# A change to a kernel

A Trainium2 kernel in Tile for eight cores. Each change is traced through the code before it is run; then its result is given, and at the end why.

## The inputs

From the reference program:

~~~python
D_MODEL = 1024
BATCH = 1
SEQ = 1024
DEPTH = 1
HEAD_DIM = 64
N_HEADS_MIX = 8
BRANCH_WIDTH = N_HEADS_MIX * HEAD_DIM
N_BRANCHES = 3
IDX_HEADS = 16
IDX_DIM = 64
TOPK_MAX = 256
Q_BLOCK = 128
D_FF = 4 * D_MODEL
LN_EPS = 1e-5
DEEPNORM_ALPHA = (2.0 * DEPTH) ** 0.25
DEEPNORM_BETA = (8.0 * DEPTH) ** -0.25
FORGET_BIAS_MEAN = 3.0
IN_SIZES = (
    BRANCH_WIDTH, BRANCH_WIDTH, BRANCH_WIDTH,
    IDX_HEADS * IDX_DIM, IDX_DIM, IDX_HEADS,
    BRANCH_WIDTH, BRANCH_WIDTH, BRANCH_WIDTH,
    N_HEADS_MIX,
    BRANCH_WIDTH, BRANCH_WIDTH, BRANCH_WIDTH,
    N_BRANCHES * D_MODEL,
)
V_SECTIONS = (2, 8, 12)
IN_COLS = sum(IN_SIZES)
kernel_name = 'hybrid_dsa_fox_stickbreak_gated_deepnorm'
_drawn_inputs = setup_float32
def setup_float32(seed: int = 0) -> dict:
    key = jax.random.key(0)
    ks = jax.random.split(key, 12)
    x = jax.random.normal(ks[0], (BATCH, SEQ, D_MODEL), jnp.float32)
    sec_keys = jax.random.split(ks[1], len(IN_SIZES))
    secs = []
    for i, size in enumerate(IN_SIZES):
        sc = D_MODEL ** -0.5 * (DEEPNORM_BETA if i in V_SECTIONS else 1.0)
        secs.append(jax.random.normal(sec_keys[i], (DEPTH, D_MODEL, size), jnp.float32) * sc)
    w_in = jnp.concatenate(secs, axis=-1)
    b_forget = FORGET_BIAS_MEAN + 0.5 * jax.random.normal(ks[2], (DEPTH, N_HEADS_MIX), jnp.float32)
    w_branch = jax.random.normal(ks[3], (DEPTH, N_BRANCHES, BRANCH_WIDTH, D_MODEL), jnp.float32) * (BRANCH_WIDTH ** -0.5 * DEEPNORM_BETA)
    w_out = jax.random.normal(ks[4], (DEPTH, D_MODEL, D_MODEL), jnp.float32) * (D_MODEL ** -0.5 * DEEPNORM_BETA)
    ln1_g = 1.0 + 0.05 * jax.random.normal(ks[5], (DEPTH, D_MODEL), jnp.float32)
    ln1_b = 0.02 * jax.random.normal(ks[6], (DEPTH, D_MODEL), jnp.float32)
    w_ff1 = jax.random.normal(ks[7], (DEPTH, D_MODEL, D_FF), jnp.float32) * (D_MODEL ** -0.5 * DEEPNORM_BETA)
    w_ff2 = jax.random.normal(ks[8], (DEPTH, D_FF, D_MODEL), jnp.float32) * (D_FF ** -0.5 * DEEPNORM_BETA)
    ln2_g = 1.0 + 0.05 * jax.random.normal(ks[9], (DEPTH, D_MODEL), jnp.float32)
    ln2_b = 0.02 * jax.random.normal(ks[10], (DEPTH, D_MODEL), jnp.float32)
    return {'x': x, 'w_in': w_in, 'b_forget': b_forget, 'w_branch': w_branch, 'w_out': w_out,
            'ln1_g': ln1_g, 'ln1_b': ln1_b, 'w_ff1': w_ff1, 'w_ff2': w_ff2,
            'ln2_g': ln2_g, 'ln2_b': ln2_b}
def setup_float32(seed=0):
    import zlib
    import numpy as np
    out = dict(_drawn_inputs(seed))
    spreads = {}
    factors = {'b_forget': 64.0, 'ln1_b': 2.736, 'ln2_b': 2.924}
    for name, (base, spread) in spreads.items():
        noise = np.random.default_rng([zlib.crc32(name.encode()), seed]).standard_normal(out[name].shape)
        drawn = base * np.exp(spread * noise) if base else spread * noise
        out[name] = __import__('jax').numpy.asarray(drawn.astype(out[name].dtype))
    for name, factor in factors.items():
        out[name] = (out[name] * factor).astype(out[name].dtype)
    return out
def setup_inputs():
    return {k: jnp.asarray(v).astype(jnp.bfloat16) for k, v in setup_float32(0).items()}
~~~

## The kernel

This version passes the check below.

~~~python
import concourse.bass as bass
from concourse import mybir
from concourse.replica_groups import get_cc_xor_peer_info
BF = mybir.dt.bfloat16
F32 = mybir.dt.float32
ACT = mybir.ActivationFunctionType
ALU = mybir.AluOpType
AX = mybir.AxisListType
ET = mybir.EngineType
NEG = -1.0e30
ALPHA = 2.0 ** 0.25
EPS = 1e-5
SCALE = 0.5 / ALPHA
N_BIS = 13
GROUPS = [list(range(8))]
def input_shard_spec():
    return {}
def kernel(tc, ins, outs):
    nc = tc.nc
    out = outs[0]
    x = ins["x"][0]
    w_in = ins["w_in"][0]
    w_branch = ins["w_branch"][0]
    pid = nc.partition_id()
    SYNC = mybir.DependencyInfo(mybir.DependencyClass.Sync, mybir.DependencyReason.DATA)
    dsp = bass.ds
    def wait_for(later, earlier):
        tc.add_manual_dep(later.ins, earlier.ins.name, SYNC, reason="prefetch order")
    from contextlib import ExitStack
    with ExitStack() as ctx:
        sb = ctx.enter_context(tc.sbuf_pool(name="sb", bufs=1))
        ps = ctx.enter_context(tc.psum_pool(name="ps", bufs=1))
        nc.scalar.preload_act_table_set("softplus")
        ctx.enter_context(tc.manual_schedule(engines={ET.PE, ET.DVE, ET.Activation}))
        def T(name, shape, dt=BF, tag=None, bufs=1):
            return sb.tile(list(shape), dt, name=name, tag=tag or name, bufs=bufs)
        def big(name):
            return ps.tile([128, 1024], F32, name=name, tag="pbig", bufs=1)
        def sm(name, shape=(128, 512), dt=F32):
            return ps.tile(list(shape), dt, name=name, tag="psm", bufs=6)
        def kslice(w, lo, n):
            return w[:, lo : lo + n].rearrange("(t p) c -> p t c", p=128)
        def headcols(base, n=64):
            return w_in[:, dsp(pid * n + base, n)].rearrange("(t p) c -> p t c", p=128)
        def exchange(dst, src, stream, gather=False):
            with tc.collective(replica_groups=GROUPS, shared_outs=[dst], sems=1, stream=stream) as cc:
                (recv,) = cc.sems
                if gather:
                    inc = cc.remote_dma_broadcast_einops(dst, src, remote_sem=recv, repeat="R p f -> S p R f")
                else:
                    inc = cc.remote_dma_broadcast_einops(dst, src, remote_sem=recv, rearrange="R p S f -> S p R f")
                cc.wait_inc(recv, inc, acquire=[dst])
        def mm(out_, lhsT, rhs, start, stop):
            return nc.tensor.matmul(out_, lhsT=lhsT, rhs=rhs, start=start, stop=stop, skip_group_check=True)
        wsm = T("wsm", [128, 8, 1112], tag="S3")
        WKI, WQK, WV, WG = 0, 128, 512, 728
        wqi = T("wqi", [128, 8, 128], tag="S1")
        xs = T("xs", [128, 8, 1024], tag="S4")
        for lo, n in ((0, 2), (2, 2), (4, 2), (6, 2)):
            nc.sync.dma_start(out=xs[:, lo : lo + n],
                              in_=x[lo * 128 : (lo + n) * 128].rearrange("(a p) c -> p a c", p=128))
            if lo == 0:
                nc.sync.dma_start(out=wqi[:], in_=headcols(1536, 128))
        nc.sync.dma_start(out=wsm[:, :, WKI : WKI + 64], in_=kslice(w_in, 2560, 64))
        nc.sync.dma_start(out=wsm[:, :, WV + 192 : WV + 200], in_=kslice(w_in, 4176, 8))
        nc.sync.dma_start(out=wsm[:, :, WV + 200 : WV + 216], in_=kslice(w_in, 2624, 16))
        for j, base in enumerate((1024, 3664, 5208)):
            nc.sync.dma_start(out=wsm[:, :, WV + 64 * j : WV + 64 * j + 64], in_=headcols(base))
        xown = T("xown", [128, 1024])
        xloads = []
        xloads.append(nc.sync.dma_start(out=xown[:], in_=x[dsp(pid * 128, 128), :]))
        for j, base in ((4, 4184), (5, 4696), (0, 0), (1, 512), (2, 2640), (3, 3152)):
            xloads.append(nc.sync.dma_start(out=wsm[:, :, WQK + 64 * j : WQK + 64 * j + 64], in_=headcols(base)))
        for j in range(3):
            xloads.append(nc.sync.dma_start(out=wsm[:, :, WG + 128 * j : WG + 128 * j + 128], in_=headcols(5720 + 1024 * j, 128)))
        gbl = T("gbl", [128, 2, 8])
        for j, nm in enumerate(("ln1_g", "ln1_b")):
            xloads.append(nc.sync.dma_start(out=gbl[:, j], in_=ins[nm][0].rearrange("(t p) -> p t", p=128)))
        bfb = T("bfb", [128, 8])
        xloads.append(nc.sync.dma_start(out=bfb[:], in_=ins["b_forget"][0].partition_broadcast(128)))
        def select(t_, op, fill, base, pattern, mult):
            nc.gpsimd.affine_select(out=t_, in_=t_, compare_op=op, fill=fill, base=base, pattern=pattern,
                                    channel_multiplier=mult)
        wz = T("wz", [128, 512])
        nc.vector.memset(wz[:], 0.0)
        identf = T("identf", [128, 128], F32)
        nc.gpsimd.memset(identf[:], 1.0)
        select(identf[:], ALU.is_equal, 0.0, 0, [[-1, 128]], 1)
        ident_ = T("ident", [128, 128])
        ident = ident_[:]
        caus = T("caus", [128, 1920], tag="H4")
        nc.vector.memset(caus[:, 0:1024], 0.0)
        nc.vector.memset(caus[:, 1024:1920], NEG)
        caus_i = nc.gpsimd.affine_select(out=caus[:, 896:1024], in_=caus[:, 896:1024], compare_op=ALU.is_ge, fill=NEG,
                                         base=0, pattern=[[-1, 128]], channel_multiplier=1)
        QF, KF, QA, KA, QS, KS = [T(n, [128, 1024]) for n in ("QF", "KF", "QA", "KA", "QS", "KS")]
        for t_ in (QA, KA):
            nc.vector.memset(t_[64:128], 0.0)
        for t_ in (QS, KS):
            for n in range(2):
                nc.scalar.copy(out=t_[64:128, 512 * n : 512 * n + 512], in_=wz[64:128])
        vall = T("vall", [128, 2, 8, 65])
        nc.vector.memset(vall[:, 0, :, 64:65], 1.0)
        nc.vector.tensor_copy(out=ident, in_=identf[:])
        def warm(k):
            wu = sm("wu")
            for _ in range(k):
                nc.tensor.matmul(wu[:], lhsT=wz[:, 0:128], rhs=wz[:], start=True, stop=True)
        warm(9)
        powt = T("powt", [128, N_BIS + 1], F32)
        for j in range(N_BIS + 1):
            nc.gpsimd.memset(powt[:, j : j + 1], 2.0 ** -(j + 1))
        io8 = T("io8", [128, 8], F32)
        for j in range(8):
            nc.gpsimd.memset(io8[:, j : j + 1], float(j + 1))
        slt = T("slt", [2, 8], F32)
        for h in range(8):
            nc.gpsimd.memset(slt[:, h : h + 1], 2.0 ** -(h + 1))
        for t_ in (QF, KF):
            nc.gpsimd.memset(t_[64:128], 0.0)
        nc.gpsimd.memset(QF[64:80], 1.0)
        nc.gpsimd.memset(KF[96:112], 1.0)
        kq = T("kq", [2, 2, 1024], tag="S6")
        kpb = T("kpb", [1, 1024], tag="nmo")
        for dst, pattern in ((kq[0:1, 0], [[8, 128], [0, 8]]), (kpb[:], [[0, 128], [1, 8]])):
            wait_for(nc.gpsimd.iota(dst, pattern=pattern, base=0, channel_multiplier=0,
                                    allow_small_or_imprecise_dtypes=True), caus_i)
        wait_for(nc.gpsimd.tensor_copy(out=kq[0:2, 1], in_=slt[:, dsp(pid, 1)].to_broadcast([2, 1024])), caus_i)
        ngD = T("ngD", [128, 512])
        nc.gpsimd.tensor_copy(out=ngD[:], in_=caus[:, 512:1024])
        xT = T("xT", [128, 8, 8, 128], tag="S2")
        def x_T(t):
            pt = sm("pt", (128, 1024), BF)
            for d in range(8):
                nc.tensor.transpose(pt[:, d * 128 : d * 128 + 128], xs[:, t, d * 128 : d * 128 + 128], ident)
            ptv = pt[:].rearrange("p (d s) -> p d s", d=8)
            nc.vector.tensor_copy(out=xT[:, t, 0:5], in_=ptv[:, 0:5])
            nc.scalar.copy(out=xT[:, t, 5:8], in_=ptv[:, 5:8])
        qis = T("qis", [128, 8, 128], tag="C3")
        qiT = T("qiT", [128, 8, 128], tag="A2")
        def qi_quarter(n):
            pq = sm("pqi", (128, 256))
            for d in range(8):
                mm(pq[:], wqi[:, d], xT[:, 2 * n : 2 * n + 2, d], d == 0, d == 7)
            nc.scalar.copy(out=qis[:, 2 * n : 2 * n + 2].rearrange("p a b -> p (a b)"), in_=pq[:])
        kio = T("kio", [128, 128], tag="kio")
        kiT = T("kiT", [128, 8, 128], tag="KIT")
        x_T(0)
        warm(1)
        x_T(1)
        warm(1)
        qi_quarter(0)
        for t in range(2, 8):
            x_T(t)
            if t == 5:
                qi_quarter(1)
        nc.vector.tensor_copy(out=wsm[:, :, WKI + 64 : WKI + 128], in_=wsm[:, :, WKI : WKI + 64])
        xoT = T("xoT", [128, 8, 128], tag="B2")
        nc.vector.tensor_copy(out=xoT[:].unsqueeze(1), in_=xT[:, dsp(pid, 1)])
        qi_quarter(2)
        qi_quarter(3)
        exchange(qiT[:], qis[:], "idx")
        pk = sm("pki", (128, 128))
        for d in range(8):
            nc.tensor.matmul(pk[:], lhsT=wsm[:, d, WKI : WKI + 128], rhs=xoT[:, d], start=d == 0, stop=d == 7)
        nc.vector.tensor_copy(out=kio[:], in_=pk[:])
        exchange(kiT[:], kio[:], "ki", gather=True)
        pw = sm("pw", (128, 16))
        for d in range(8):
            nc.tensor.matmul(pw[:], lhsT=xoT[:, d], rhs=wsm[:, d, WV + 200 : WV + 216], start=d == 0, stop=d == 7)
        wi = T("wi", [128, 16], F32)
        nc.vector.tensor_copy(out=wi[:], in_=pw[:])
        dg = T("dg", [128, 16, 128], tag="E4")
        for h in [h for h in range(16) if h // 2 not in (3, 6)]:
            (nc.vector if h < 6 else nc.gpsimd).tensor_scalar(out=dg[:, h], in0=ident, scalar1=wi[:, h : h + 1],
                                                              scalar2=None, op0=ALU.mult)
        va = T("va", [128, 8, 64])
        vf, vs = [vall[:, j] for j in range(2)]
        fw = T("fw", [128, 8, 8], F32)
        VAall = T("VAall", [128, 8, 512], tag="S4")
        def v_proj(t2):
            pv = sm("pv", (128, 400))
            for i in range(2):
                t = 2 * t2 + i
                for d in range(8):
                    ticks.append(mm(pv[:, 200 * i : 200 * i + 200], xT[:, t, d],
                                    wsm[:, d, WV : WV + 200], d == 0, d == 7))
            pvv = pv[:].rearrange("p (i c) -> p i c", i=2)
            ts = slice(2 * t2, 2 * t2 + 2)
            nc.scalar.copy(out=fw[:, ts], in_=pvv[:, :, 192:200])
            nc.scalar.copy(out=va[:, ts], in_=pvv[:, :, 0:64])
            for b_ in range(2):
                nc.scalar.copy(out=vall[:, b_, ts, 0:64], in_=pvv[:, :, 64 + 64 * b_ : 128 + 64 * b_])
        ticks = []
        st = T("st", [128, 16], F32)
        psc = [sm("psc%d" % n) for n in range(2)]
        pairs = [(0, hp) for hp in range(8)] + [(1, hp) for hp in (0, 3, 1, 2, 6, 4, 5, 7)]
        pooled = (3, 6, 9, 12)
        done = [0, 0]
        pool_adds = []
        rls = {}
        extrema = []
        def dots(i):
            n, hp = pairs[i]
            if i % 6 < 4:
                rl = T("rl", [128, 2, 512], tag="rl", bufs=4)
            else:
                rl = T("rl", [128, 2, 512], tag=("gt", "W8")[i % 2])
            rls[i] = rl
            two = i % 3 != 2
            p = None if two else big("pd")
            pds = [sm("pd%d" % o) for o in range(2)] if two else [p[:, 0:512], p[:, 512:1024]]
            for o in range(2):
                ticks.append(mm(pds[o][:] if two else pds[o], qiT[64 * o : 64 * o + 64, hp],
                                kiT[64 * o : 64 * o + 64, 4 * n : 4 * n + 4].rearrange("p a b -> p (a b)"), True, True))
            if two:
                if i in pooled:
                    for o in range(2):
                        nc.vector.tensor_scalar(out=rl[:, o], in0=pds[o][:], scalar1=0.0,
                                                scalar2=wi[:, 2 * hp + o : 2 * hp + o + 1], op0=ALU.max, op1=ALU.mult)
                    pool_adds.append(nc.gpsimd.tensor_tensor(out=rl[:, 0], in0=rl[:, 0], in1=rl[:, 1], op=ALU.add))
                    if extrema:
                        extrema.pop(0)()
                else:
                    on_act = i - 1 in pooled
                    if on_act:
                        nc.scalar.activation(out=rl[:, 0], in_=pds[0][:], func=ACT.Relu)
                    else:
                        nc.vector.tensor_scalar(out=rl[:, 0], in0=pds[0][:], scalar1=0.0, scalar2=None, op0=ALU.max)
                        if extrema:
                            extrema.pop(0)()
                    nc.scalar.activation(out=rl[:, 1], in_=pds[1][:], func=ACT.Relu)
            else:
                nc.scalar.activation(out=rl[:].rearrange("p a b -> p (a b)"), in_=p[:], func=ACT.Relu)
        def acc(i):
            n, hp = pairs[i]
            done[n] += 1
            parts = [(ident, 0)] if i in pooled else [(dg[:, 2 * hp + o], o) for o in range(2)]
            for w_, o in parts:
                mm(psc[n][:], w_, rls[i][:, o], done[n] == 1 and o == 0, done[n] == 8 and w_ is parts[-1][0])
            if done[n] == 8:
                for col, op in ((12 + n, ALU.min), (2 + n, ALU.max)):
                    extrema.append(lambda col=col, op=op: nc.vector.tensor_reduce(
                        out=st[:, col : col + 1], in_=psc[n][:], axis=AX.X, op=op))
        v_proj(0)
        for i in range(3):
            dots(i)
            if i == 0:
                dots0 = ticks[-1]
                for ld in xloads:
                    wait_for(ld, dots0)
        v_proj(1)
        for k in range(0, 16, 3):
            early = 3
            for i in range(k + 3, min(k + 3 + early, 16)):
                dots(i)
            for i in sorted(range(k, min(k + early, 16)), key=lambda i: i in pooled):
                acc(i)
        for e_ in extrema:
            e_()
        class _Later:
            def __getattr__(self, nm):
                def call(*a_, **k_):
                    i = getattr(nc.gpsimd, nm)(*a_, **k_)
                    wait_for(i, pool_adds[-1])
                    return i
                return call
        gp = _Later()
        def gsel(t_, op, fill_, base, pattern, mult):
            gp.affine_select(out=t_, in_=t_, compare_op=op, fill=fill_, base=base, pattern=pattern,
                             channel_multiplier=mult)
        ngT = T("ngT", [128, 128])
        ngTs = T("ngTs", [128, 128])
        gp.memset(ngT[:], 0.0)
        gp.memset(ngTs[:], 0.0)
        gsel(ngT[:], ALU.is_ge, NEG, 0, [[1, 128]], -1)
        gsel(ngTs[:], ALU.is_gt, NEG, 0, [[1, 128]], -1)
        ntri = T("ntri", [128, 128])
        gp.memset(ntri[:], -1.0)
        gsel(ntri[:], ALU.is_ge, 0.0, 0, [[-1, 128]], 1)
        utri = T("utri", [128, 128], F32)
        gp.memset(utri[:], 1.0)
        gsel(utri[:], ALU.is_ge, 0.0, 0, [[1, 128]], -1)
        onesf = T("onesf", [128, 128], F32)
        gp.memset(onesf[:], 1.0)
        nupp = T("nupp", [128, 128])
        gp.memset(nupp[:], -1.0)
        gsel(nupp[:], ALU.is_gt, 0.0, 0, [[1, 128]], -1)
        mone = T("mone", [128, 1], F32)
        gp.memset(mone[:], -1.0)
        blk = T("blk", [16, 2, 8])
        gp.memset(blk[:], 1.0)
        gsel(blk[:], ALU.is_equal, 0.0, 0, [[-8, 2], [-1, 8]], 1)
        blk2 = T("blk2", [128, 8])
        for p0 in (64, 96):
            gp.tensor_tensor(out=blk2[p0 : p0 + 16], in0=blk[:, 0], in1=blk[:, 1], op=ALU.add)
        nc.sync.dma_start(out=KA[80:81, :], in_=kq[0:1, 0])
        nc.sync.dma_start(out=KA[81:82, :], in_=kpb[0:1])
        nc.sync.dma_start(out=QA[80:82, :], in_=kq[0:2, 1])
        mhalf = T("mhalf", [128, 1], F32)
        gp.memset(mhalf[:], -0.5)
        for t2 in range(2, 4):
            v_proj(t2)
        exchange(VAall[:], va[:].rearrange("p a b -> p (a b)"), "va", gather=True)
        def headqk(j, qt, kt_, ns_=(0, 1)):
            for n in ns_:
                ns = slice(n * 512, n * 512 + 512)
                p = sm("pqk")
                for d in range(8):
                    ticks.append(mm(p[:], wsm[:, d, WQK + 128 * j : WQK + 128 * j + 128], xT[:, 4 * n : 4 * n + 4, d], d == 0, d == 7))
                nc.scalar.activation(out=qt[0:64, ns], in_=p[0:64], func=ACT.Copy, scale=0.125)
                nc.scalar.copy(out=kt_[0:64, ns], in_=p[64:128])
        headqk(2, QS, KS)
        QAo = T("QAo", [128, 8, 128], tag="B2")
        KAall = T("KAall", [128, 8, 1024], tag="S1")
        fb = T("fb", [128, 8, 8], F32)
        nc.gpsimd.tensor_tensor(out=fb[:], in0=fw[:], in1=bfb[:].unsqueeze(1).to_broadcast([128, 8, 8]), op=ALU.add)
        headqk(0, QA, KA)
        exchange(KAall[:], KA[:], "ka", gather=True)
        exchange(QAo[:], QA[:].rearrange("p (a b) -> p a b", a=8), "qa")
        sp = T("sp", [128, 8], F32)
        nc.scalar.activation(out=sp[:], in_=fb[:, :, dsp(pid, 1)].rearrange("p t o -> p (t o)"), func=ACT.Softplus,
                             scale=-1.0)
        pre = T("pre", [128, 8], F32)
        nc.gpsimd.memset(pre[:, 0:1], 0.0)
        for t in range(1, 8):
            nc.gpsimd.tensor_tensor(out=pre[:, t : t + 1], in0=pre[:, t - 1 : t], in1=sp[:, t - 1 : t], op=ALU.add)
        def rows_split(src, eng, nm):
            hb = T("hb" + nm, [128, 8])
            h16 = T("h16" + nm, [128, 16], F32)
            eng.tensor_copy(out=hb[:], in_=src)
            eng.tensor_copy(out=h16[:, 0:8], in_=hb[:])
            eng.tensor_tensor(out=h16[:, 8:16], in0=src, in1=hb[:], op=ALU.subtract)
            return h16
        def rows_T(h16):
            pT = sm("pT", (16, 128))
            nc.tensor.transpose(pT[:], h16[:], identf[:])
            return pT
        def rows_put(pT, dst, p0):
            rw = T("rw%d" % p0, [128, 128])
            nc.scalar.copy(out=rw[p0 : p0 + 16], in_=pT[:])
            for a in (0, 4):
                nc.gpsimd.tensor_tensor(out=dst[p0 : p0 + 16, 128 * a : 128 * a + 512].rearrange("p (a b) -> p a b", a=4),
                                        in0=rw[p0 : p0 + 16].unsqueeze(1).to_broadcast([16, 4, 128]),
                                        in1=blk2[p0 : p0 + 16, a : a + 4].unsqueeze(2).to_broadcast([16, 4, 128]), op=ALU.mult)
        lps = T("lps", [128, 12, 512], tag="S8")
        def stick_z(pz, c, kt, q0, last):
            diag = kt >= 4 * c
            mm(pz[:, q0:512], KS[:, kt * 128 : kt * 128 + 128], QS[:, 512 * c + q0 : 512 * c + 512], True,
               last and not diag)
            if diag:
                mm(pz[:, q0 : q0 + 128], ident, ngTs[:], False, last)
        def stick_sp(c, kts):
            for kt in kts:
                q0 = max(0, kt - 4 * c) * 128
                pz = sm("pzs")
                mm(pz[:, q0:512], KS[:, kt * 128 : kt * 128 + 128], QS[:, 512 * c + q0 : 512 * c + 512], True, True)
                nc.scalar.activation(out=lps[:, 4 * c + kt, q0:512], in_=pz[:, q0:512], func=ACT.Softplus)
                if kt >= 4 * c:
                    blk_ = lps[:, 4 * c + kt, q0 : q0 + 128]
                    nc.gpsimd.affine_select(out=blk_, in_=blk_, compare_op=ALU.is_gt, fill=0.0, base=0,
                                            pattern=[[1, 128]], channel_multiplier=-1)
        stick_sp(0, (3, 2, 1, 0))
        headqk(1, QF, KF, (0,))
        stick_sp(1, (7, 6, 5, 4))
        headqk(1, QF, KF, (1,))
        pc = sm("pc", (128, 8))
        nc.tensor.matmul(pc[:], lhsT=utri[:], rhs=sp[:], start=True, stop=False)
        nc.tensor.matmul(pc[:], lhsT=onesf[:], rhs=pre[:], start=False, stop=True)
        negc = T("negc", [128, 8], F32)
        nc.scalar.copy(out=negc[:], in_=pc[:])
        h16c = rows_split(negc[:], nc.gpsimd, "c")
        stick_sp(1, (3, 2, 1, 0))
        sc = T("sc", [128, 1024], F32, tag="F4")
        junk = T("junk", [128, 1024], tag="rl", bufs=4)
        cnt = T("cnt", [128, N_BIS], F32)
        cl = T("cl", [128, N_BIS], F32)
        mid = T("mid", [128, N_BIS + 1], F32)
        steps = T("steps", [128, N_BIS + 1], F32)
        base = T("base", [128, N_BIS + 1], F32)
        dlt = T("dlt", [128, N_BIS + 1], F32)
        v8 = T("v8", [128, 8], F32)
        oh = T("oh", [128, 8], F32)
        nmo = T("nmo", [128, 1024], tag="nmo")
        V = nc.vector
        V.tensor_tensor(out=st[:, 0:1], in0=st[:, 12:13], in1=st[:, 13:14], op=ALU.min)
        V.tensor_tensor(out=st[:, 3:4], in0=st[:, 2:3], in1=st[:, 3:4], op=ALU.max)
        for n in range(2):
            V.scalar_tensor_tensor(out=sc[:, 512 * n : 512 * n + 512], in0=psc[n][:], scalar=st[:, 0:1],
                                   in1=caus[:, dsp(896 + 512 * n - pid * 128, 512)], op0=ALU.subtract, op1=ALU.add)
        V.tensor_tensor(out=st[:, 1:2], in0=st[:, 3:4], in1=st[:, 0:1], op=ALU.subtract)
        V.tensor_scalar(out=steps[:], in0=powt[:], scalar1=st[:, 1:2], scalar2=None, op0=ALU.mult)
        V.tensor_copy(out=mid[:, 0:1], in_=steps[:, 0:1])
        V.tensor_scalar(out=junk[:], in0=sc[:], scalar1=mid[:, 0:1], scalar2=None, op0=ALU.is_ge, op1=ALU.add,
                        accum_out=cnt[:, 0:1])
        nc.gpsimd.tensor_tensor(out=base[:, 0:1], in0=mid[:, 0:1], in1=steps[:, 1:2], op=ALU.subtract)
        for j in range(N_BIS):
            V.tensor_scalar(out=dlt[:, j : j + 1], in0=cnt[:, j : j + 1], scalar1=255.5, scalar2=steps[:, j : j + 1],
                            op0=ALU.is_ge, op1=ALU.mult)
            if j < N_BIS - 1:
                V.scalar_tensor_tensor(out=junk[:], in0=sc[:], scalar=dlt[:, j : j + 1],
                                       in1=base[:, j : j + 1].to_broadcast([128, 1024]), op0=ALU.subtract,
                                       op1=ALU.is_ge, accum_out=cnt[:, j + 1 : j + 2])
                nc.gpsimd.tensor_tensor(out=mid[:, j + 1 : j + 2], in0=base[:, j : j + 1], in1=dlt[:, j : j + 1], op=ALU.add)
                nc.gpsimd.tensor_tensor(out=base[:, j + 1 : j + 2], in0=mid[:, j + 1 : j + 2],
                                        in1=steps[:, j + 2 : j + 3], op=ALU.subtract)
            else:
                V.tensor_tensor(out=mid[:, j + 1 : j + 2], in0=base[:, j : j + 1], in1=dlt[:, j : j + 1], op=ALU.add)
        lastm, lasts = mid[:, N_BIS : N_BIS + 1], steps[:, N_BIS : N_BIS + 1]
        V.tensor_tensor(out=st[:, 6:7], in0=lastm, in1=lasts, op=ALU.add)
        vv = T("vv", [128, 1024], F32, tag="H4")
        V.scalar_tensor_tensor(out=cl[:], in0=cnt[:], scalar=255.5, in1=cnt[:], op0=ALU.is_lt, op1=ALU.mult)
        V.scalar_tensor_tensor(out=vv[:], in0=sc[:], scalar=st[:, 6:7], in1=sc[:], op0=ALU.is_lt, op1=ALU.mult)
        V.tensor_tensor(out=st[:, 5:6], in0=lastm, in1=lasts, op=ALU.subtract)
        V.tensor_reduce(out=st[:, 7:8], in_=cl[:], axis=AX.X, op=ALU.max)
        V.max(out=v8[:], in_=vv[:])
        V.tensor_scalar(out=st[:, 8:9], in0=st[:, 7:8], scalar1=-1.0, scalar2=256.0, op0=ALU.mult, op1=ALU.add)
        V.tensor_scalar(out=st[:, 9:10], in0=st[:, 8:9], scalar1=8.0, scalar2=None, op0=ALU.min)
        V.scalar_tensor_tensor(out=oh[:], in0=io8[:], scalar=st[:, 9:10], in1=v8[:], op0=ALU.is_equal, op1=ALU.mult,
                               accum_out=st[:, 10:11])
        V.tensor_tensor(out=st[:, 11:12], in0=st[:, 10:11], in1=st[:, 5:6], op=ALU.max)
        topk_done = V.tensor_scalar(out=nmo[:], in0=sc[:], scalar1=st[:, 11:12], scalar2=NEG, op0=ALU.is_lt, op1=ALU.mult)
        OFS = T("OFS", [128, 8, 128], tag="C3")
        gs = T("gs", [128, 8, 384], tag="W8")
        gt = T("gt", [128, 8, 384])
        sstate = {}
        stick_order = [(1, 7), (0, 3), (1, 6), (1, 5), (0, 2), (1, 4), (1, 3), (0, 1), (1, 2), (1, 1), (0, 0), (1, 0)]
        as2 = T("as2", [128, 2, 512], tag="KIT")
        for c, kt in stick_order:
            if kt < 4 * c + 3:
                lq0 = max(0, kt + 1 - 4 * c) * 128
                i = nc.gpsimd.tensor_tensor(out=lps[:, 4 * c + kt, lq0:512], in0=lps[:, 4 * c + kt, lq0:512],
                                            in1=lps[:, 4 * c + kt + 1, lq0:512], op=ALU.add)
                wait_for(i, topk_done)
        def stick_a(c, kt):
            def go():
                if not sstate:
                    sstate["po"] = sm("pos")
                q0 = max(0, kt - 4 * c) * 128
                lq0 = max(0, kt + 1 - 4 * c) * 128
                first = kt == 4 * c + 3
                pz = sm("pzs2")
                stick_z(pz, c, kt, q0, False)
                mm(pz[:, q0:512], ntri[:], lps[:, 4 * c + kt, q0:512], False, first)
                if not first:
                    mm(pz[:, lq0:512], nupp[:], lps[:, 4 * c + kt + 1, lq0:512], False, True)
                sstate["n"] = sstate.get("n", 0) + 1
                as_ = as2[:, sstate["n"] % 2]
                sstate[c, kt] = (as_, q0)
                nc.scalar.activation(out=as_[:, q0:512], in_=pz[:, q0:512], func=ACT.Exp)
            return go
        def stick_b(c, kt):
            def go():
                po = sstate["po"]
                as_, q0 = sstate[c, kt]
                for j in range(q0 // 128, 4):
                    i = 4 * c + j
                    ticks.append(mm(po[:, 64 * i : 64 * i + 64], as_[:, j * 128 : j * 128 + 128], vs[:, kt, 0:64],
                                    i == 7 and kt == 7, c == 1 and kt == 0 and j == 3))
                if c == 1 and kt == 0:
                    nc.vector.tensor_scalar(out=OFS[:, :, 64:128], in0=po[:].rearrange("p (j d) -> p j d", j=8), scalar1=SCALE,
                                            scalar2=None, op0=ALU.mult)
            return go
        fstate = {}
        def fox_a(c, kt):
            def go():
                if kt == 0:
                    fstate[c] = sm("pof", (128, 260))
                q0 = max(0, kt - 4 * c) * 128
                pz = sm("pzf")
                diag = kt >= 4 * c
                mm(pz[:, q0:512], KF[:, kt * 128 : kt * 128 + 128], QF[:, 512 * c + q0 : 512 * c + 512], True, not diag)
                if diag:
                    mm(pz[:, q0 : q0 + 128], ident, ngT[:], False, True)
                pf = T("pf", [128, 512], tag="pf", bufs=4)
                fstate[c, kt] = (pf, q0)
                nc.scalar.activation(out=pf[:, q0:512], in_=pz[:, q0:512], func=ACT.Exp)
            return go
        def fox_b(c, kt):
            def go():
                po = fstate[c]
                pf, q0 = fstate[c, kt]
                nk = 4 * c + 4
                pov = po[:].rearrange("p (j d) -> p j d", j=4)
                for j in range(q0 // 128, 4):
                    ticks.append(mm(pov[:, j], pf[:, j * 128 : j * 128 + 128], vf[:, kt], kt == 0 and j == 0,
                                    kt == nk - 1))
                if kt == nk - 1:
                    rc = T("rc", [128, 4], F32, tag="rc", bufs=2)
                    nc.vector.reciprocal(out=rc[:], in_=pov[:, :, 64])
                    nc.vector.scalar_tensor_tensor(out=OFS[:, 4 * c : 4 * c + 4, 0:64], in0=pov[:, :, 0:64], scalar=SCALE,
                                                   in1=rc[:].unsqueeze(2).to_broadcast([128, 4, 64]), op0=ALU.mult,
                                                   op1=ALU.mult)
            return go
        nf = T("nf", [128, 8], F32)
        nfp = T("nfp", [128, 4], F32)
        fox_jobs = []
        for r in range(8):
            w = 128 * (r + 1)
            for i, lo in enumerate(range(0, w, 512)):
                fox_jobs.append((r, i, lo, min(w, lo + 512)))
        def fox_max(job):
            r, i, lo, hi = job
            p = sm("pmf")
            diag = hi == 128 * (r + 1)
            mm(p[:, 0 : hi - lo], QF[:, r * 128 : r * 128 + 128], KF[:, lo:hi], True, True)
            dst = nf[:, r : r + 1] if r < 4 or i else nfp[:, r - 4 : r - 3]
            if diag:
                nc.vector.tensor_tensor_reduce(out=p[:, 0 : hi - lo], in0=p[:, 0 : hi - lo], in1=ngD[:, 512 - (hi - lo) : 512],
                                               scale=-1.0, scalar=-NEG, op0=ALU.add, op1=ALU.min, accum_out=dst)
            else:
                nc.vector.tensor_reduce(out=dst, in_=p[:, 0 : hi - lo], axis=AX.X, op=ALU.max, negate=True)
        def gate(u):
            n, br = u // 3, u % 3
            pg = sm("pg")
            for d in range(8):
                ticks.append(mm(pg[:], wsm[:, d, WG + 128 * br : WG + 128 * br + 128], xT[:, 4 * n : 4 * n + 4, d],
                                d == 0, d == 7))
            nc.scalar.activation(out=gs[:, 4 * n : 4 * n + 4, 128 * br : 128 * br + 128],
                                 in_=pg[:].rearrange("p (a b) -> p a b", a=4), func=ACT.Tanh, scale=0.5)
        fill = []
        def fox_fin():
            V.tensor_tensor(out=nf[:, 4:8], in0=nf[:, 4:8], in1=nfp[:], op=ALU.min)
            sstate["h16f"] = rows_split(nf[:], nc.vector, "f")
        def fox_rows():
            rows_put(rows_T(sstate["h16f"]), QF, 96)
        def gate_send():
            exchange(gt[:], gs[:], "gate")
        NG = 4
        mx = [(0.25, lambda job=job: fox_max(job)) for job in fox_jobs]
        def maxima(k):
            for _ in range(k):
                if mx:
                    fill.append(mx.pop(0))
        for t in range(NG, 6):
            fill.append((2.1, lambda t=t: gate(t)))
            maxima(3)
        fill.append((0, gate_send))
        def chain(tiles, a, b, lag, ca, cb):
            r = []
            for i in range(len(tiles) + lag):
                step = []
                if i >= lag:
                    step.append((cb, b(*tiles[i - lag])))
                if i < len(tiles):
                    step.append((ca, a(*tiles[i])))
                r.append(step)
            return r
        fox = chain([(0, 0), (0, 1), (0, 2), (0, 3)] + [(1, k) for k in range(8)], fox_a, fox_b, 3, 0.35, 0.12)
        stick = chain(stick_order, stick_a, stick_b, 2, 0.9, 0.12)
        for i, step in enumerate(stick):
            maxima(1)
            if i == 5:
                fill.append((0, fox_fin))
            if i == 7:
                fill.append((0.1, fox_rows))
            fill += step
            for _ in range(2 if i > 8 else 1 if i > 7 else 0):
                if fox:
                    fill += fox.pop(0)
        for step in fox:
            fill += step
        owed = [0.0]
        def run(us):
            owed[0] += us
            while fill and owed[0] > 0:
                cost, f = fill.pop(0)
                f()
                owed[0] -= cost
        OA2 = T("OA2", [128, 4, 128])
        OAq = T("OAq", [128, 8, 64])
        na = T("na", [128, 8], F32)
        sums = T("sums", [128, 8], F32)
        rca = T("rca", [128, 8], F32)
        poa = sm("poa")
        LS, P, PT = {}, {}, {}
        PT2 = T("PT2", [128, 2, 8, 128], tag="H4")
        def dsa_logits(h):
            p = big("pl")
            for n in range(2):
                ns = slice(n * 512, n * 512 + 512)
                ticks.append(mm(p[:, ns], QAo[:, h], KAall[:, h, ns], True, True))
            LS[h] = T("ls_", [128, 1024], F32, tag=("E4", "F4")[h % 2])
            nc.vector.tensor_tensor_reduce(out=LS[h][:], in0=p[:], in1=nmo[:], scale=-1.0, scalar=-NEG,
                                           op0=ALU.add, op1=ALU.min, accum_out=na[:, h : h + 1])
        def dsa_exp(h):
            P[h] = T("pa", [128, 1024], tag="rl", bufs=4)
            nc.scalar.activation(out=P[h][:], in_=LS[h][:], func=ACT.Exp, scale=-1.0, bias=na[:, h : h + 1],
                                 accum_out=sums[:, h : h + 1])
        def dsa_T(h, evac=nc.vector.tensor_copy):
            pt = sm("ptd", (128, 1024), BF)
            for kt in range(8):
                nc.tensor.transpose(pt[:, kt * 128 : kt * 128 + 128], P[h][:, kt * 128 : kt * 128 + 128], ident)
            PT[h] = PT2[:, h % 2]
            evac(out=PT[h].rearrange("p a b -> p (a b)"), in_=pt[:])
        def dsa_av(h):
            for kt in range(8):
                ticks.append(mm(poa[:, 64 * h : 64 * h + 64], PT[h][:, kt], VAall[:, h, 64 * kt : 64 * kt + 64],
                                h == 0 and kt == 0, h == 7 and kt == 7))
        def dsa_recip(g):
            hs = slice(4 * g, 4 * g + 4)
            nc.vector.reciprocal(out=rca[:, hs], in_=sums[:, hs])
        def dsa_out(g):
            hs = slice(4 * g, 4 * g + 4)
            if not g:
                dsa_recip(g)
            nc.vector.scalar_tensor_tensor(out=OAq[:, hs], in0=poa[:, 256 * g : 256 * g + 256].rearrange("p (a b) -> p a b", a=4),
                                           scalar=SCALE, in1=rca[:, hs].unsqueeze(2).to_broadcast([128, 4, 64]),
                                           op0=ALU.mult, op1=ALU.mult)
        def dsa_outT(g, evac=nc.vector.tensor_copy):
            pt = sm("pto2", (128, 256), BF)
            for j in range(2):
                nc.tensor.transpose(pt[:, j * 128 : j * 128 + 128],
                                    OAq[:, 4 * g + 2 * j : 4 * g + 2 * j + 2].rearrange("p a b -> p (a b)"), ident)
            evac(out=OA2[:, 2 * g : 2 * g + 2].rearrange("p a b -> p (a b)"), in_=pt[:])
        OFq = T("OFq", [128, 8, 128], tag="A2")
        for t in range(NG):
            gate(t)
            if t == 0:
                rows_put(rows_T(h16c), KF, 64)
        dsa_logits(0)
        rem = sum(c_ for c_, _ in fill)
        share = rem / 12
        run(share)
        dsa_exp(0)
        for h in range(6):
            dsa_logits(h + 1)
            run(share if h < 5 else 1e9)
            if h == 5:
                exchange(OFq[:], OFS[:], "fs")
            if h:
                dsa_av(h - 1)
            dsa_T(h, nc.scalar.copy if h < 1 else nc.vector.tensor_copy)
            dsa_exp(h + 1)
            if h < 5:
                run(share)
            if h == 4:
                dsa_out(0)
        def fetch(dst, src, at=None):
            i = nc.sync.dma_start(out=dst, in_=src)
            if at is not None:
                wait_for(i, ticks[min(at, len(ticks) - 1)])
            return i
        w1 = [T("w1_%d" % j, [128, 8, 1024], tag=tg) for j, tg in enumerate(("S7", "S8", "S4", "S2"))]
        w1s = ins["w_ff1"][0].rearrange("(t p) c -> p t c", p=128)
        wo = T("wo", [128, 8, 1024], tag="S6")
        wos = ins["w_out"][0].rearrange("(t p) c -> p t c", p=128)
        wbfs = T("wbfs", [128, 8, 1024], tag="S5")
        wba = T("wba", [128, 4, 1024], tag="W8")
        for j, p0 in ((1, 0), (2, 64)):
            for q in range(2):
                fetch(wbfs[p0 : p0 + 64, 4 * q : 4 * q + 4],
                      w_branch[j].rearrange("(h p) c -> p h c", p=64)[:, 4 * q : 4 * q + 4], 32)
        for q in range(4):
            fetch(wo[:, 2 * q : 2 * q + 2], wos[:, 2 * q : 2 * q + 2], 36 + q)
        for q in range(4):
            fetch(w1[0][:, 2 * q : 2 * q + 2], w1s[:, 2 * q : 2 * q + 2, 0:1024], 130 + 8 * q)
        for q in range(2):
            fetch(wba[:, 2 * q : 2 * q + 2], w_branch[0].rearrange("(h p) c -> p h c", p=128)[:, 2 * q : 2 * q + 2])
        for q in range(4):
            fetch(w1[3][:, 2 * q : 2 * q + 2], w1s[:, 2 * q : 2 * q + 2, 3072:4096])
        mg = [T("mg%d" % j, [128, 1024], tag="rl", bufs=4) for j in range(3)]
        def gated(p, br, b0, nb):
            nc.vector.scalar_tensor_tensor(out=mg[br][:, b0 * 128 : (b0 + nb) * 128].rearrange("p (a b) -> p a b", a=nb),
                                           in0=gt[:, b0 : b0 + nb, br * 128 : br * 128 + 128], scalar=1.0,
                                           in1=p.rearrange("p (a b) -> p a b", a=nb), op0=ALU.add, op1=ALU.mult)
        def add_fs(n):
            ns = slice(n * 512, n * 512 + 512)
            nc.gpsimd.tensor_tensor(out=mg[1][:, ns], in0=mg[1][:, ns], in1=mg[2][:, ns], op=ALU.add)
        pys = {}
        pycols = ((0, 512), (512, 256), (768, 256))
        def py_init(n):
            lo, w = pycols[n]
            pys[n] = sm("py%d" % n, (128, w))
            mm(pys[n][:], ident, xown[:, lo : lo + w], True, False)
        OFSr = T("OFSr", [128, 8, 128], tag="QF")
        def merge_fs(b0, nb, pfs, hs=range(8)):
            for h in hs:
                for b_ in range(nb):
                    for o in range(2):
                        c0 = 128 * (b0 + b_)
                        mm(pfs[o][:, 128 * b_ : 128 * b_ + 128], wbfs[64 * o : 64 * o + 64, h, c0 : c0 + 128],
                           OFSr[64 * o : 64 * o + 64, h], h == 0 and b_ == 0, h == 7 and b_ == nb - 1)
        dsa_logits(7)
        py_init(0)
        send_tick = ticks[-1]
        dsa_T(6, nc.scalar.copy)
        pt = sm("pto3", (128, 1024), BF)
        for h in range(8):
            nc.tensor.transpose(pt[:, h * 128 : h * 128 + 128], OFq[:, h], ident)
        for hh in range(2):
            nc.vector.tensor_copy(out=OFSr[:, 4 * hh : 4 * hh + 4].rearrange("p a b -> p (a b)"),
                                  in_=pt[:, 512 * hh : 512 * hh + 512])
        dsa_av(5)
        dsa_outT(0)
        dsa_exp(7)
        pfs = [sm("pfs%d" % o)[:] for o in range(2)]
        merge_fs(0, 4, pfs)
        dsa_av(6)
        dsa_T(7, nc.scalar.copy)
        for o in range(2):
            gated(pfs[o], 1 + o, 0, 4)
        add_fs(0)
        pfb = big("pfb")
        pfs = [pfb[:, 512 * o : 512 * o + 256] for o in range(2)]
        merge_fs(4, 2, pfs)
        dsa_recip(1)
        gated(pfs[0], 1, 4, 2)
        dsa_av(7)
        dsa_out(1)
        gated(pfs[1], 2, 4, 2)
        pfs = [sm("pfs%d" % o)[:, 0:256] for o in range(2)]
        merge_fs(6, 2, pfs, range(6))
        dsa_outT(1, nc.scalar.copy)
        merge_fs(6, 2, pfs, range(6, 8))
        puas = [sm("pua%d" % n)[:] for n in range(2)]
        def up_a(n, js):
            for b_ in range(4):
                for j in js:
                    c0 = 512 * n + 128 * b_
                    mm(puas[n][:, 128 * b_ : 128 * b_ + 128], wba[:, j, c0 : c0 + 128], OA2[:, j], j == 0 and b_ == 0,
                       j == 3 and b_ == 3)
        for o in range(2):
            gated(pfs[o], 1 + o, 6, 2)
        add_fs(1)
        up_a(0, (0, 1))
        mT = T("mT", [128, 8, 128], tag="B2")
        up_a(0, (2, 3))
        up_a(1, range(4))
        for n in range(2):
            for i in range(2):
                gated(puas[n][:, 256 * i : 256 * i + 256], 0, 4 * n + 2 * i, 2)
            for i in range(2):
                b0 = 4 * n + 2 * i
                cs = slice(128 * b0, 128 * b0 + 256)
                nc.vector.tensor_tensor(out=mT[:, b0 : b0 + 2].rearrange("p a b -> p (a b)"), in0=mg[0][:, cs],
                                        in1=mg[1][:, cs], op=ALU.add)
        late = []
        w2 = []
        for j, tg in enumerate(("S3", "S1", "S5", "S6")):
            w2.append(T("w2_%d" % j, [128, 8, 1024], tag=tg))
            src = ins["w_ff2"][0][j * 1024 : (j + 1) * 1024].rearrange("(t p) c -> p t c", p=128)
            for q in range(4):
                late.append(fetch(w2[j][:, 2 * q : 2 * q + 2], src[:, 2 * q : 2 * q + 2]))
            if j == 0:
                for jj in (1, 2):
                    for q in range(4):
                        late.append(fetch(w1[jj][:, 2 * q : 2 * q + 2],
                                          w1s[:, 2 * q : 2 * q + 2, 1024 * jj : 1024 * jj + 1024]))
        for i in late[4:]:
            wait_for(i, send_tick)
        lng, lngi = [], []
        for nm, tg in (("ln1_g", "KF"), ("ln1_b", "QA"), ("ln2_g", "QS"), ("ln2_b", "KS")):
            t_ = T(nm, [128, 1024], tag=tg)
            lngi.append(nc.sync.dma_start(out=t_[:], in_=ins[nm][0].partition_broadcast(128)))
            lng.append(t_)
        for i in lngi:
            wait_for(i, send_tick)
        bs1 = T("bs1", [128, 3, 6], F32)
        py_init(1)
        py_init(2)
        def stats(bs, q, p, lo):
            nc.vector.bn_stats(out=bs[:, q], in_=p[:, lo : lo + 256])
        for n, ds_ in ((0, range(4)), (1, range(4)), (2, range(4)), (0, range(4, 8)), (1, range(4, 8)), (2, range(4, 8))):
            lo, w = pycols[n]
            for d in ds_:
                mm(pys[n][:], mT[:, d], wo[:, d, lo : lo + w], False, d == 7)
            if 7 in ds_:
                nc.vector.bn_stats(out=bs1[:, n], in_=pys[n][:])
        def aggr(bs, nm, eps):
            mv = T("mv" + nm, [128, 6], F32)
            nc.vector.bn_aggr(out=mv[:, 0:2], in_=bs[:])
            nc.vector.tensor_scalar(out=mv[:, 2:3], in0=mv[:, 1:2], scalar1=eps, scalar2=None, op0=ALU.add)
            pw_ = nc.gpsimd.tensor_tensor(out=mv[:, 3:4], in0=mv[:, 2:3], in1=mhalf[:], op=ALU.pow)
            return mv, pw_
        gbT = T("gbT", [128, 2, 8], F32)
        nc.gpsimd.tensor_copy(out=gbT[:], in_=gbl[:])
        mv1, pow1 = aggr(bs1, "1", EPS / ALPHA**2)
        xn = T("xn", [128, 1024], tag="rl", bufs=4)
        nc.vector.tensor_scalar(out=mv1[:, 4:5], in0=mv1[:, 0:1], scalar1=-1.0, scalar2=None, op0=ALU.mult)
        for n in (1, 2):
            lo, w = pycols[n]
            nc.scalar.activation(out=xn[:, lo : lo + w], in_=pys[n][:], func=ACT.Identity, scale=1.0, bias=mv1[:, 4:5])
        nc.vector.tensor_scalar(out=xn[:, 0:512], in0=pys[0][:], scalar1=mv1[:, 0:1], scalar2=None, op0=ALU.subtract)
        for lo, hi in ((0, 128), (128, 512), (512, 1024)):
            nc.vector.tensor_scalar(out=xn[:, lo:hi], in0=xn[:, lo:hi], scalar1=mv1[:, 3:4], scalar2=None, op0=ALU.mult)
        x1T = T("x1T", [128, 8, 128], tag="KA")
        warm(8)
        pts = {}
        for ds_ in ((0, 1), (2,), (3, 4, 6), (5, 7)):
            pt = sm("ptx", (128, 512), BF)
            for j, d in enumerate(ds_):
                pts[d] = pt[:, j * 128 : j * 128 + 128]
        for d in range(8):
            nc.tensor.transpose(pts[d], xn[:, d * 128 : d * 128 + 128], ident)
        for d in range(8):
            if d in (2, 5, 7):
                nc.scalar.activation(out=x1T[:, d], in_=pts[d], func=ACT.Identity, scale=gbT[:, 0, d : d + 1],
                                     bias=gbT[:, 1, d : d + 1])
            else:
                nc.vector.tensor_scalar(out=x1T[:, d], in0=pts[d], scalar1=gbT[:, 0, d : d + 1],
                                        scalar2=gbT[:, 1, d : d + 1], op0=ALU.mult, op1=ALU.add)
        x1b = T("x1b", [128, 1024], tag="A2")
        nc.vector.tensor_tensor(out=x1b[:], in0=xn[:], in1=lng[0][:], op=ALU.mult)
        wait_for(nc.gpsimd.tensor_scalar(out=lng[1][:], in0=lng[1][:], scalar1=ALPHA, scalar2=None, op0=ALU.mult), pow1)
        nc.vector.scalar_tensor_tensor(out=x1b[:], in0=x1b[:], scalar=ALPHA, in1=lng[1][:], op0=ALU.mult, op1=ALU.add)
        hT = T("hT", [128, 32, 128], tag="W8")
        for g in range(8):
            ph = sm("ph")
            for d in range(8):
                for j in range(4):
                    f = 4 * g + j
                    mm(ph[:, j * 128 : j * 128 + 128], w1[f // 8][:, d, (f % 8) * 128 : (f % 8) * 128 + 128], x1T[:, d],
                       d == 0 and j == 0, d == 7 and j == 3)
            hr = T("hr", [128, 512], tag="pf", bufs=4)
            nc.scalar.activation(out=hr[:], in_=ph[:], func=ACT.Relu)
            nc.vector.tensor_tensor(out=hT[:, 4 * g : 4 * g + 4].rearrange("p a b -> p (a b)"), in0=hr[:], in1=hr[:],
                                    op=ALU.mult)
        bs2 = T("bs2", [128, 4, 6], F32)
        p2 = []
        for lo, n in ((0, 512), (512, 256), (768, 256)):
            p = sm("py2", (128, n))
            p2 += [p[:, l_ : l_ + 256] for l_ in range(0, n, 256)]
            mm(p[:], ident, x1b[:, lo : lo + n], True, False)
            for f in range(32):
                mm(p[:], hT[:, f], w2[f // 8][:, f % 8, lo : lo + n], False, f == 31)
            for l_ in range(0, n, 256):
                stats(bs2, (lo + l_) // 256, p, l_)
        mv2, _ = aggr(bs2, "2", EPS)
        xn2 = T("xn2", [128, 1024], tag="rl", bufs=4)
        ob = T("ob", [128, 1024], tag="C3")
        every = [T("every%d" % k, [128, 8, 256], tag=tg) for k, tg in enumerate(("S7", "S8", "S4", "S2"))]
        def centre(q):
            cs = slice(q * 256, q * 256 + 256)
            nc.vector.scalar_tensor_tensor(out=xn2[:, cs], in0=p2[q], scalar=mv2[:, 0:1], in1=lng[2][:, cs],
                                           op0=ALU.subtract, op1=ALU.mult)
        def finish(q):
            cs = slice(q * 256, q * 256 + 256)
            nc.vector.scalar_tensor_tensor(out=ob[:, cs], in0=xn2[:, cs], scalar=mv2[:, 3:4], in1=lng[3][:, cs],
                                           op0=ALU.mult, op1=ALU.add)
        centre(0)
        centre(1)
        finish(0)
        finish(1)
        for q in (2, 3):
            centre(q)
            finish(q)
        NP = 4
        W = 1024 // NP
        with tc.collective(replica_groups=GROUPS, shared_outs=[e_[:] for e_ in every], sems=NP, stream="idx") as cc:
            for arm in tc.SwitchCoreId([ET.Pool], n=128):
                me = arm.logical % 8
                if me:
                    peer = get_cc_xor_peer_info(arm.logical, me)
                    for k in range(NP):
                        cc.remote_dma(every[k][:, me], ob[:, W * k : W * k + W], remote_sem=cc.sems[k], pid=peer.peer_pid,
                                      routing_id=peer.peer_routing_id, dma_engine_mask=peer.peer_dma_mask)
                else:
                    cc.wait_entry_barrier(synchronizes=[e_[:] for e_ in every])
                    total = sum(bin(get_cc_xor_peer_info(arm.logical + r, r).peer_dma_mask).count("1") for r in range(1, 8))
                    for k in range(NP):
                        cc.wait_inc(cc.sems[k], total, acquire=[every[k][:]])
        with tc.If(pid == 0):
            nc.sync.dma_start(out=out[0, 0:128, 0:768], in_=ob[:, 0:768])
            for k in range(NP):
                nc.sync.dma_start(out=out[0, 128:1024, W * k : W * k + W].rearrange("(r i) f -> i r f", i=128),
                                  in_=every[k][:, 1:8])
            nc.sync.dma_start(out=out[0, 0:128, 768:1024], in_=ob[:, 768:1024])
~~~

## The check

Each version is built for the chip and then run in the instruction-level simulator with its race detector on. The run must end, and the outputs must be finite and agree with the reference within bounds. A version can fail by a data race, a semaphore race, a deadlock, NaN or inf, wrong values, a read of memory that it has not written, or a refusal by the build. The simulator fills memory that was never written with NaN and refuses most reads of bytes that still belong to an earlier tile. Tile gives a tile its slot at its first write; tiles of one tag take their slots in the order in which the code first writes them, while other ready work may be reordered; a deadlock over slots is found when the kernel is built. The race detector takes semaphore waits and drains, with what follows from them, as order. Queue order serves between TensorE's matmuls and transposes, except in the row-tile case below; on another engine it does not order a compute instruction's write after an earlier compute instruction's read, whatever the distance. It also counts as data races, when nothing orders them, two engines on one PSUM bank and 32-partition quadrant, reads included; two matmuls from different row tiles of one tiling mode into one bank and quadrant; and two Pool instructions in which different Q7 cores both read or both write the same 16 partitions, the cores being counted from each operand's start partition. A wait on an engine's compute instruction covers its earlier compute instructions. Most reads of SBUF or PSUM bytes last written under another tensor's name are refused, padding included.

## Change 1, to the kernel above

~~~diff
--- before.py
+++ after.py
@@ -526,7 +526,7 @@
             rows_put(rows_T(sstate["h16f"]), QF, 96)
         def gate_send():
             exchange(gt[:], gs[:], "gate")
-        NG = 4
+        NG = 5
         mx = [(0.25, lambda job=job: fox_max(job)) for job in fox_jobs]
         def maxima(k):
             for _ in range(k):
@@ -534,7 +534,7 @@
                     fill.append(mx.pop(0))
         for t in range(NG, 6):
             fill.append((2.1, lambda t=t: gate(t)))
-            maxima(3)
+            maxima(4)
         fill.append((0, gate_send))
         def chain(tiles, a, b, lag, ca, cb):
             r = []
~~~

### Trace

1. The diff, in order.
   - Hunk 1: `NG = 4` becomes 5. It bounds `for t in range(NG): gate(t)` (issued before `dsa_logits(0)`) and `for t in range(NG, 6)` (queued in `fill`). It touches `gs` columns, `psm` tiles "pg", `ticks` positions and `rem`/`share`.
   - Hunk 2: `maxima(3)` becomes `maxima(4)` inside that loop. It alters how many `fox_max` closures enter `fill` ahead of `gate_send`. It touches the order of writes to `nf` and `nfp` against `fox_fin`.

2. Gates. Before: 0..3 direct, 4 and 5 queued. After: 0..4 direct, 5 queued. All six are still issued once. `gate(u)` uses n = u//3 and br = u%3, so u=4 fills gs rows 4..7, columns 128..256, and u=5 rows 4..7, columns 256..384. `fill.append((0, gate_send))` still follows gate(5), so `gs` is complete before `exchange(gt[:], gs[:], "gate")`.

3. Do the "pg" tiles run out of `psm` slots with one more direct gate? `poa = sm("poa")` precedes the gates, but a slot is taken at first write, which is in `dsa_av(0)`. Each pg is read by one Tanh activation and then freed. Five in a row, with one "pT" between, rotate through six slots, and `psc` was last read by the `sc` build far earlier. No cycle arises.

4. Do the `ticks` indices used by `fetch` shift? Appended before the gates are 64 from `v_proj` (4 calls of 16), 32 from `dots`, and 16 each from `headqk(2)`, `headqk(0)` and the two halves of `headqk(1)`: 144. Indices 32 to 39 and 130, 138 lie below that; 146 and 154 lie in gate(0) and gate(1). All of these name the same matmuls as before.

5. Count the maxima. `fox_jobs`: r = 0..3 have w ≤ 512, one job each, 4 jobs; r = 4..7 have w = 640..1024, two jobs each, 8 jobs. Total 12. Indices 10 and 11 are (7, 0, 0, 512) and (7, 1, 512, 1024).
   - Before: the loop ran for t = 4 and 5, 3 each, 6 queued.
   - After: the loop runs for t = 5 only, 4 queued (indices 0..3).

6. The stick loop: `for i, step in enumerate(stick): maxima(1)`, then `if i == 5: fill.append((0, fox_fin))`. Trip i=0 queues one, and by i=5 six have been queued ahead of `fox_fin`. Before: 6+6 = 12, every job. After: 4+6 = 10, indices 0..9. Trip i=6 queues index 10, trip i=7 index 11, both behind `fox_fin`.

7. What do the late jobs write? `dst = nf[:, r : r + 1] if r < 4 or i else nfp[:, r - 4 : r - 3]`. Index 10 (r=7, i=0) writes nfp[:, 3:4]. Index 11 (r=7, i=1) writes nf[:, 7:8]. `fox_fin` does `V.tensor_tensor(out=nf[:, 4:8], in0=nf[:, 4:8], in1=nfp[:], op=ALU.min)`, which reads both columns.

8. Could something else have written those columns earlier? `nf = T("nf", [128, 8], F32)` and `nfp` have their own tags with one slot each, and no memset of either is printed. Columns 0..6 of `nf` and 0..2 of `nfp` are written by jobs 0..9; column 7 and column 3 by nothing.

9. Could the scheduler put jobs 10 and 11 first? VectorE is under `tc.manual_schedule(engines={ET.PE, ET.DVE, ET.Activation})`, and `run` pops `fill` strictly from the front. The dependency recorded is also read before write: the late jobs become writes after `fox_fin`'s read. The order is fixed on every schedule.

10. Consequence. The `min` takes two unwritten operands in column 7, so no valid value is there to win. The result goes into `rows_split(nf[:], nc.vector, "f")`; `fox_rows` at i=7 transposes that h16 into QF partitions 96..111, used by the `pzf` matmuls. The fresh bytes hold the NaN fill, so NaN would follow downstream if the read itself were let through. Job 11 afterwards overwrites nf[:, 7:8], but `h16f` was already formed.

11. Remaining place: `rem` falls by 2.1 for the gate moved out, so `share` shrinks; `run(1e9)` at h == 5 still empties `fill` before `exchange(OFq[:], OFS[:], "fs")`. No job is lost.

12. Weighing: the only fault found is the early `fox_fin`, certain on every schedule. The first symptom is a VectorE read of never-written columns of `nf` and `nfp`; NaN further on is the second face of the same fault. The forecast is a failure by reading unwritten memory.

Verdict before the run: it reads memory that it has not written, or goes out of bounds (chance of passing: 3 in 100).

### Result

The version read memory that it had not written, or went out of bounds.

~~~text
concourse.bass_interp.WorkerFailure: Worker process crashed during simulation: 3 (exit code 1), 4 (exit code 1), 6 (exit code 1), 8 (exit code 1)
Worker 3 raised RuntimeError: Attempt to read data for sbuf tensor nf_914 (id: 92) accessed memory that's partially uninitialized
(The other workers' errors are in this exception's `raised`, and on stderr.)
~~~

## Trying a fix

Steps 6 to 8 found it: worker 3's `nf_914` is the `nf` tile that `fox_fin` reads as `nf[:, 4:8]`, column 7 still unwritten. Queued jobs before `fox_fin` must be 12; `maxima(4)` gives 10, so the single remaining trip needs 6.

~~~diff
--- before.py
+++ after.py
@@ -535,5 +535,5 @@
         for t in range(NG, 6):
             fill.append((2.1, lambda t=t: gate(t)))
-            maxima(4)
+            maxima(6)
         fill.append((0, gate_send))
         def chain(tiles, a, b, lag, ca, cb):
~~~

One trip queues 6 jobs and stick trips 0 to 5 queue 6 more, so all 12 precede `fox_fin` and `fox_rows`, and every column of `nf` and `nfp` is written. `NG = 5` stays. Six "pmf" tiles in a row rotate through the `psm` slots, each freed by its VectorE reduction. The smaller `share` moves boundaries between queued work and the DSA heads; a slot cycle there is the remaining, small risk. Chance of passing: 93 in 100.

The patched version passed the check.

The run confirms the count: with `maxima(6)` all 12 jobs stand ahead of `fox_fin`, and no slot cycle appeared; the patched version was not run on a chip. The patch cures the fault and keeps `NG = 5`. It gives up the smaller batch: `gate_send` now stands behind six maxima, as in the passing kernel, instead of four. Keeping `maxima(4)` and appending `fox_fin` at i = 7, before `fox_rows`, would also put every job first.

## Why change 1 failed

The deciding rule, that a read of unwritten memory is refused, comes from the check and the message. The wrong order comes from the code. The passing kernel was protected by its count: two trips of `maxima(3)` plus six from the stick loop make 12.

The order is wrong on a chip too: `fox_fin` would take whatever bytes lie in column 7 for row block 7, and `rows_split` and `fox_rows` would carry them into `QF`, with the later maxima arriving too late. The value is a shift common to one query's logits, which the division by the row sum in `fox_b` cancels unless the stray value is inf or NaN, is so large that the float32 sum loses the logits, or makes an exponential overflow or underflow, so whether the outputs would be wrong is not settled here.

The trace in hindsight. The forecast was right. Steps 5 to 7 decided it, and they hold; step 8's column list and step 4's 144 ticks both recount correctly. The result settles that the unwritten read stops the run before any NaN travels on, which step 10 had left conditional. The message names `nf` only; the unwritten column of `nfp`, which step 12 named beside it, would be read by the same instruction and rests on the code. Both columns are written in time in the patched version.

To carry over. When a change alters the trip count of a loop that also feeds a work queue, recount how many jobs stand ahead of the consumer queued at a fixed position, and check that every column it reads is among theirs.
